# A change to a kernel

A Trainium2 kernel in Tile. Each change is traced through the code before it is run; then its result is given, and at the end why.

## The inputs

From the reference program:

~~~python
D_MODEL = 1024
BATCH = 1
SEQ = 256
DEPTH = 1
GRID_W = 64
CTX_LEN = 256
MIX_WIDTH = D_MODEL // 2
HEAD_DIM = 64
GQA_HEADS = MIX_WIDTH // HEAD_DIM
GQA_KV_HEADS = GQA_HEADS // 4
NA_HEADS = MIX_WIDTH // HEAD_DIM
NA_WIN_ROWS = 8
NA_WIN_COLS = 16
FOURIER_WIDTH = MIX_WIDTH
FOURIER_GROUPS = 4
FOURIER_GROUP_DIM = FOURIER_WIDTH // FOURIER_GROUPS
CONV_WIDTH = MIX_WIDTH
CONV_KERNEL = 31
N_BRANCHES = 4
N_EXPERTS = 16
N_EXPERT_GROUPS = 4
EXPERTS_PER_GROUP = N_EXPERTS // N_EXPERT_GROUPS
TOP_K = 2
EXPERT_FF = D_MODEL // 2
Q_BLOCK = 128
ROPE_THETA = 10000.0
EPS = 1e-6
ATTN_SCALE = HEAD_DIM ** -0.5
GQA_Q_WIDTH = GQA_HEADS * HEAD_DIM
GQA_KV_WIDTH = GQA_KV_HEADS * HEAD_DIM
NA_WIDTH = NA_HEADS * HEAD_DIM
PROJ_SIZES = (GQA_Q_WIDTH, GQA_KV_WIDTH, GQA_KV_WIDTH, NA_WIDTH, NA_WIDTH, NA_WIDTH,
              FOURIER_WIDTH, 2 * CONV_WIDTH, N_BRANCHES * D_MODEL)
PROJ_SPLITS = tuple(int(v) for v in np.cumsum(PROJ_SIZES)[:-1])
def setup_inputs(seed: int = 0) -> dict:
    key = jax.random.key(seed)
    ks = jax.random.split(key, 22)
    D = D_MODEL
    def nrm(k, shape, std):
        return jax.random.normal(k, shape, jnp.float32) * std
    return {
        "x": nrm(ks[0], (BATCH, SEQ, D), 1.0),
        "c": nrm(ks[1], (BATCH, D), 1.0),
        "ctx": nrm(ks[2], (BATCH, CTX_LEN, D), 1.0),
        "c_ctx": nrm(ks[3], (D,), 1.0),
        "w_mod": nrm(ks[4], (DEPTH, D, 6 * D), 0.5 * D ** -0.5),
        "b_mod": nrm(ks[5], (DEPTH, 6 * D), 0.02),
        "norm1_g": 1.0 + nrm(ks[6], (DEPTH, D), 0.02),
        "norm2_g": 1.0 + nrm(ks[7], (DEPTH, D), 0.02),
        "w_in": nrm(ks[8], (DEPTH, D, IN_WIDTH), D ** -0.5),
        "q_norm_g": 1.0 + nrm(ks[9], (DEPTH, HEAD_DIM), 0.02),
        "k_norm_g": 1.0 + nrm(ks[10], (DEPTH, HEAD_DIM), 0.02),
        "na_rpb": nrm(ks[11], (DEPTH, NA_HEADS, 2 * NA_WIN_ROWS - 1, 2 * NA_WIN_COLS - 1), 0.02),
        "conv_w": nrm(ks[12], (DEPTH, CONV_KERNEL, CONV_WIDTH), CONV_KERNEL ** -0.5),
        "conv_b": nrm(ks[13], (DEPTH, CONV_WIDTH), 0.01),
        "conv_norm_g": 1.0 + nrm(ks[14], (DEPTH, CONV_WIDTH), 0.02),
        "w_branch": nrm(ks[15], (DEPTH, N_BRANCHES, MIX_WIDTH, D), MIX_WIDTH ** -0.5),
        "w_out": nrm(ks[16], (DEPTH, D, D), D ** -0.5),
        "w_router": nrm(ks[17], (D, N_EXPERTS), D ** -0.5),
        "router_bias": nrm(ks[18], (N_EXPERTS,), 0.01),
        "w_expert_gu": nrm(ks[19], (DEPTH, N_EXPERTS, D, 2 * EXPERT_FF), D ** -0.5),
        "w_expert_down": nrm(ks[20], (DEPTH, N_EXPERTS, EXPERT_FF, D), EXPERT_FF ** -0.5),
        "final_norm_g": 1.0 + nrm(ks[21], (D,), 0.02),
    }
def setup_inputs(seed=0):
    import zlib
    import numpy as np
    out = dict(_drawn_inputs(seed))
    spreads = {}
    factors = {'norm1_g': 5.516,
     'q_norm_g': 5.938,
     'k_norm_g': 8.0,
     'na_rpb': 64.0,
     'conv_b': 28.343,
     'conv_norm_g': 38.879,
     'final_norm_g': 7.511,
     'norm2_g': 7.797,
     'router_bias': 3.606}
    for name, (base, spread) in spreads.items():
        noise = np.random.default_rng([zlib.crc32(name.encode()), seed]).standard_normal(out[name].shape)
        drawn = base * np.exp(spread * noise) if base else spread * noise
        out[name] = __import__('jax').numpy.asarray(drawn.astype(out[name].dtype))
    for name, factor in factors.items():
        out[name] = (out[name] * factor).astype(out[name].dtype)
    return out
~~~

## The kernel

This version passes the check below. Parts that the changes do not touch are left out, as marked.

~~~python
from contextlib import ExitStack
import numpy as np
import concourse.bass as bass
import concourse.tile as tile
from concourse import mybir
from concourse._compat import with_exitstack
F32 = mybir.dt.float32
F32R = mybir.dt.float32r
I32 = mybir.dt.int32
BF16 = mybir.dt.bfloat16
AF = mybir.ActivationFunctionType
ALU = mybir.AluOpType
AX = mybir.AxisListType
ET = mybir.EngineType
PSUM = bass.MemoryType.PSUM
P = 128
D = 1024
S = 256
NK = D // P
NT = S // P
HD = 64
NH = 8
MIX = 512
IN_W = 7936
NE = 16
FF = 512
CAP = 64
KC = 31
EPS = 1e-6
GRID_W = 64
NEG = -1.0e30
_PK = {}
# ... lines 33 to 40 left out
PKW = _off
@with_exitstack
def mixer_moe(ctx: ExitStack, tc: tile.TileContext, A, out, dbg=None):
    nc = tc.nc
    V, SC, G, PE = nc.vector, nc.scalar, nc.gpsimd, nc.tensor
    def dump(name, ap):
        if dbg is not None and name in dbg:
            nc.gpsimd.dma_start(dbg[name], ap)
    N_W, N_H = 4, 9
    cp = ctx.enter_context(tc.tile_pool(name="cp", bufs=1))
    small = ctx.enter_context(tc.tile_pool(name="small", bufs=4))
    wp = ctx.enter_context(tc.tile_pool(name="wp", bufs=N_W))
    hp = ctx.enter_context(tc.tile_pool(name="hp", bufs=N_H))
    banks = {}
    def set_banks(stack, name, **n):
        banks["pool"] = stack.enter_context(tc.tile_pool(name=name, bufs=1, space=PSUM))
        banks["n"] = n
    def pt(tag, name):
        return banks["pool"].tile([P, 512], F32, tag=tag, bufs=banks["n"][tag], name=name)
    def mm_t(name):
        return pt("mm", name)
    def sc_t(name):
        return pt("sc", name)
    def tr_t(name):
        return pt("tr", name)
    def o_t(name):
        return pt("o", name)
    pk = cp.tile([P, PKW], F32, name="pk")
    nc.scalar.dma_start(pk, A["pk"])
    def pks(n):
        o, w = _PK[n]
        return pk[:, o : o + w]
# ... lines 73 to 75 left out
    xs = cp.tile([P, NT, D], F32, name="xs")
    nc.scalar.dma_start(xs, A["x"].rearrange("(t p) d -> p t d", p=P))
    g1c = cp.tile([P, NK], F32, name="g1c")
    a1 = cp.tile([P, NK, 2], F32, name="a1")
    sh1 = cp.tile([P, NK, 2], F32, name="sh1")
    a2 = cp.tile([P, NK], F32, name="a2")
    sh2 = cp.tile([P, NK], F32, name="sh2")
    crow = cp.tile([P, NE], F32, name="crow")
    G2 = [cp.tile([P, 512], F32, name=f"G2_{i}") for i in range(2)]
    def rstd_of(dst, ssum, n, cols):
        G.tensor_scalar(dst, ssum, 1.0 / n, EPS, op0=ALU.mult, op1=ALU.add)
        G.tensor_tensor(dst, dst, mhalf[:, 0:1].to_broadcast([P, cols]) if cols > 2 else mhalf[:, :cols], op=ALU.pow)
    rp = ctx.enter_context(tc.tile_pool(name="rp", bufs=1))
    ident16 = rp.tile([P, P], BF16, name="ident16")
# ... lines 90 to 92 left out
    hl = phase_a.enter_context(tc.tile_pool(name="hl", bufs=6))
    mp = phase_a.enter_context(tc.tile_pool(name="mp", bufs=1))
    wr2 = mp.tile([P, NK, NE], F32, name="wr2")
    tri16 = mp.tile([P, P], BF16, name="tri16")
    ones16 = mp.tile([P, P], BF16, name="ones16")
    G.tensor_copy(tri16, pks("tri"))
    G.tensor_copy(ones16, ones)
    def big(name, dt=F32):
        return hp.tile([P, 2048], dt, tag="h", name=name)
    def t4(name, shape):
        n = int(np.prod(shape[1:]))
        t = mp.tile([P, 1152], F32, tag="t4", bufs=4, name=name)[:, :n]
        return t if len(shape) == 2 else t.rearrange("p (a b) -> p a b", a=shape[1])
    def t2(name, shape=(P, 512)):
        t = mp.tile([P, 512], F32, tag="t2", bufs=7, name=name)
        if len(shape) == 2:
            return t
        if len(shape) == 3:
            return t.rearrange("p (a b) -> p a b", a=shape[1])
        return t.rearrange("p (a b c) -> p a b c", a=shape[1], b=shape[2])
    cc = pks("cc").rearrange("p (k r) -> p k r", r=2)
    cth = small.tile([P, NK, 2], F32, name="cth", tag="cth", bufs=1)
    SC.activation(cth, cc, AF.Tanh, scale=0.5)
    csil = mp.tile([P, NK, 32], F32, name="csil")
    V.memset(csil, 0.0)
    V.scalar_tensor_tensor(cth, cth, 1.0, cc, op0=ALU.add, op1=ALU.mult)
    V.tensor_scalar_mul(csil[:, :, 0:2], cth, 0.5)
    bm = pks("bm").rearrange("p (s j b) -> p s j b", s=3, j=4)
    def mod_set(s, out):
        acc = pt("md", f"mod{s}")
        for k in range(NK):
            wm = wp.tile([P, 2048], F32, tag="w", name=f"wm{s}_{k}")
            nc.sync.dma_start(wm, A["w_mod"][k * P : (k + 1) * P, 2048 * s : 2048 * (s + 1)])
            for j in range(4):
                PE.matmul(acc[32 * j : 32 * j + 32, :], csil[:, k, :], wm[:, 512 * j : 512 * (j + 1)],
                          start=(k == 0), stop=(k == NK - 1))
            yield
        m = t2(f"m{s}")
        for h in range(2):
            (V.tensor_copy if h else SC.copy)(m[:, 256 * h : 256 * h + 256], acc[:, 256 * h : 256 * h + 256])
        t = tr_t(f"mt_{s}")
        for b in range(4):
            PE.transpose(t[:, 128 * b : 128 * (b + 1)], m[:, 128 * b : 128 * (b + 1)], ident)
        mt = small.tile([P, 4, 4, 2], F32, name=f"mc_{s}", tag="mc", bufs=2)
        V.tensor_tensor(mt.rearrange("p j b r -> p b j r"), t.rearrange("p (b j r) -> p b j r", b=4, j=4)[:, :, :, 0:2],
                        bm[:, s].rearrange("p j b -> p b j").unsqueeze(3).to_broadcast([P, 4, 4, 2]), op=ALU.add)
        out.append(mt)
    def mod_vec(i, dst):
        acc = mp.tile([P, D], F32, name=f"acc{i}", tag="macc", bufs=1)
        for k2 in range(NK // 2):
            wm = wp.tile([P, 2, D], F32, tag="w", name=f"wv{i}_{k2}")
            nc.sync.dma_start(wm, A["w_mod"][2 * P * k2 : 2 * P * (k2 + 1), D * i : D * (i + 1)]
                              .rearrange("(k p) n -> p k n", p=P))
            for k in (2 * k2, 2 * k2 + 1):
                for j in range(2):
                    s = slice(512 * j, 512 * j + 512)
                    if k == 0:
                        V.tensor_scalar_mul(acc[:, s], wm[:, k % 2, s], csil[:, k, 0:1])
                    else:
                        V.scalar_tensor_tensor(acc[:, s], wm[:, k % 2, s], csil[:, k, 0:1], acc[:, s],
                                               op0=ALU.mult, op1=ALU.add)
                yield
        t = pt("md", f"mt_{i}")
        for b in range(NK):
            PE.matmul(t[:, 2 * b : 2 * b + 2], acc[:, P * b : P * (b + 1)], ones[:, 0:2], start=True, stop=True)
        V.tensor_tensor(dst, t[:, : 2 * NK].rearrange("p (b r) -> p b r", r=2)[:, :, 0],
                        pks("bm")[:, NK * i : NK * (i + 1)], op=ALU.add)
    def row_of(t, col, m=P):
        for b in range(4):
            PE.matmul(t[:, P * b : P * (b + 1)], col[:, b : b + 1].to_broadcast([P, m]), ident, start=True, stop=True)
    def turned_norm(src, dst, xT, name):
        ssum = small.tile([P, NT], F32, name=f"ss{name}", tag="ss")
        for t in range(NT):
            SC.activation(xT[:, 1024 * t : 1024 * (t + 1)], src[:, t, :], AF.Square, accum_out=ssum[:, t : t + 1])
        rstd = small.tile([P, NT], F32, name=f"rs{name}", tag="rs")
        rstd_of(rstd, ssum, D, NT)
        for t in range(NT):
            V.tensor_scalar_mul(dst[:, t, :], src[:, t, :], rstd[:, t : t + 1])
        for kk in range(4):
            tp = tr_t(f"xtr{name}{kk}")
            for k2 in range(2):
                for t in range(NT):
                    PE.transpose(tp[:, 256 * k2 + 128 * t : 256 * k2 + 128 * (t + 1)],
                                 dst[:, t, (2 * kk + k2) * P : (2 * kk + k2 + 1) * P], ident)
            (SC.copy if kk % 2 else V.tensor_copy)(xT[:, 512 * kk : 512 * (kk + 1)], tp)
        return xT.rearrange("p (k t) -> p k t", k=NK)
    H = []
    def modulated(xT, r, name):
        hi = big(f"hhi{name}", F32R).rearrange("p (k t) -> p k t", k=NK)
        lo = big(f"hlo{name}", F32R).rearrange("p (k t) -> p k t", k=NK)
        for k in range(NK):
            f = xT[:, k, :]
# ... lines 185 to 202 left out
    def side_work():
        for every, first, steps, g in list(aside):
            if n_prod[0] >= first and n_prod[0] % every == 0:
                for _ in range(steps):
                    if next(g, "end") == "end":
                        aside[:] = [a for a in aside if a[3] is not g]
                        break
    def stream(src, kt, name, sub=V.tensor_tensor):
        raw = wp.tile([P, 2048], F32, tag="w", name=f"w_{name}")
        n = 2048 // kt
        nc.sync.dma_start(raw.rearrange("p (k n) -> p k n", k=kt), src.rearrange("(k p) n -> p k n", p=P))
        ws = []
        for q in range(2):
            s = slice(1024 * q, 1024 * (q + 1))
            w = [hl.tile([P, 1024], F32R, tag="hl", name=f"w{c}_{name}{q}") for c in "hl"]
            SC.copy(w[0], raw[:, s])
            sub(w[1], raw[:, s], w[0].bitcast(F32), op=ALU.subtract)
            ws.append([v.rearrange("p (k n) -> p k n", n=n) for v in w])
        return ws
    def product(src, kt, targets, name, ws=None):
        ws = ws or stream(src, kt, name)
        for dst, f in targets:
            for k in range(kt):
                w = ws[2 * k // kt]
                for wi, xi in ((0, 0), (0, 1), (1, 0)):
                    a, b = f(k, w[wi][:, k % (kt // 2), :], xi)
                    PE.matmul(dst, a, b, start=(k == 0 and wi + xi == 0), stop=(k == kt - 1 and wi == 1))
        n_prod[0] += 1
        side_work()
    def tok_major(X, t):
        return lambda k, w, xi: (X[xi][:, k, 128 * t : 128 * (t + 1)], w)
    def ch_major(X, ct):
        return lambda k, w, xi: (w[:, 128 * ct : 128 * (ct + 1)], X[xi][:, k, :])
    def in_cols(c0, name, kind, rs=(0,), ws=None):
        accs = [mm_t(f"{name}_{r}") for r in rs]
        targets = [(a[:, 256 * i : 256 * (i + 1)], kind(H[r], i)) for a, r in zip(accs, rs) for i in range(2)]
        product(A["w_in"][:, c0 : c0 + 256], NK, targets, name, ws)
        return accs
    def halves(acc):
        return acc.rearrange("p (c q) -> p c q", c=2)
    ws0 = stream(A["w_in"][:, :256], NK, "gq0", G.tensor_tensor)
    modulated(xlT, 0, "l")
# ... lines 245 to 247 left out
    for n in ("q", "k"):
        ccs = mp.tile([P, NT, HD], F32, name=f"rc{n}")
        sss = mp.tile([P, NT, HD], F32, name=f"rs{n}")
        G.tensor_tensor(ccs, ropec, pks(f"{n}g").unsqueeze(1).to_broadcast([P, NT, HD]), op=ALU.mult)
        G.tensor_tensor(sss, ropes, pks(f"{n}gs").unsqueeze(1).to_broadcast([P, NT, HD]), op=ALU.mult)
        rt[n] = (ccs, sss)
    def rest_of_mod():
# ... lines 255 to 258 left out
        V.tensor_tensor(wr2, wr, a2.unsqueeze(2).to_broadcast([P, NK, NE]), op=ALU.mult)
        t = pt("md", "crow")
        for k in range(NK):
            PE.matmul(t[:, :NE], sh2[:, k : k + 1].to_broadcast([P, P]), wr[:, k, :], start=(k == 0), stop=(k == NK - 1))
        V.tensor_copy(crow, t[:, :NE])
        yield
        yield from mod_vec(2, g1c)
        g2c = small.tile([P, NK], F32, name="g2c", tag="g2c", bufs=1)
# ... lines 267 to 273 left out
        yield
    aside.append((1, 2, 1, rest_of_mod()))
    def rope(dst, src, n, t, nh):
        ccs, sss = rt[n]
        b = lambda ap: ap.unsqueeze(1).to_broadcast([P, nh, ap.shape[-1]])
        tmp = mp.tile([P, nh, HD], F32, name=f"ropet_{n}{t}", tag=f"ropet{n}", bufs=1)
        V.tensor_tensor(tmp[:, :, 0::2], src[:, :, 1::2], b(sss[:, t, 0::2]), op=ALU.mult)
        V.tensor_tensor(tmp[:, :, 1::2], src[:, :, 0::2], b(sss[:, t, 1::2]), op=ALU.mult)
        V.tensor_tensor(src, src, b(ccs[:, t, :]), op=ALU.mult)
        V.tensor_tensor(dst, src, tmp, op=ALU.add)
    def head_rstd(dst, src, nh, name):
        sq = t2(f"sq_{name}")[:, : nh * HD].rearrange("p (h d) -> p h d", h=nh)
        SC.activation(sq, src, AF.Square)
        V.tensor_reduce(dst, sq, axis=AX.X, op=ALU.add)
        rstd_of(dst, dst, HD, nh)
    def split(hi, lo, src, scale=None):
        if scale is None:
            SC.copy(hi, src)
            V.tensor_sub(lo, src, hi.bitcast(F32))
        else:
            SC.activation(hi, src, AF.Copy, scale=scale)
            V.scalar_tensor_tensor(lo, src, scale, hi.bitcast(F32), op0=ALU.mult, op1=ALU.subtract)
    qG = big("qG", F32R).rearrange("p (a i q) -> p a i q", a=2, i=4)
    qs = mp.tile([P, NT, NH], F32, name="qs")
    gq = [in_cols(256 * c, f"gq{c}", tok_major, ws=None if c else ws0)[0] for c in range(2)]
    ctxs = big("ctxs").rearrange("p (t d) -> p t d", t=NT)
    nc.sync.dma_start(ctxs, A["ctx"].rearrange("(t p) d -> p t d", p=P))
    modulated(turned_norm(ctxs, ctxs, big("xTc"), "c"), 1, "c")
    for t in range(NT):
        qq = t2(f"qq{t}", (P, NH, HD))
        for c in range(2):
            SC.copy(qq[:, 4 * c : 4 * c + 4, :], gq[c][:, 256 * t : 256 * t + 256].rearrange("p (h d) -> p h d", h=4))
        head_rstd(qs[:, t, :], qq, NH, f"q{t}")
        G.tensor_scalar_mul(qs[:, t, :], qs[:, t, :], HD ** -0.5)
        qr = t2(f"qr{t}", (P, 4, 2, HD))
        for g in range(2):
            rope(qr[:, :, g, :], qq[:, 4 * g : 4 * g + 4, :], "q", t, 4)
        tp = tr_t(f"qtr{t}")
        for i in range(4):
            PE.transpose(tp[:, 128 * i : 128 * (i + 1)], qr[:, i].rearrange("p g d -> p (g d)"), ident)
        s = slice(128 * t, 128 * (t + 1))
        split(qG[:, 0, :, s], qG[:, 1, :, s], tp.rearrange("p (i q) -> p i q", i=4))
    kT = mp.tile([P, 2, 4, P], F32R, name="kT")
    vg = mp.tile([P, 4, P], F32, name="vg")
    gkv = in_cols(512, "gkv", tok_major, (0, 1))
    for r in range(2):
        for t in range(NT):
            kt = 2 * r + t
            acc = gkv[r][:, 256 * t : 256 * t + 256]
            SC.copy(vg[:, kt, :], acc[:, 128:256])
            kk = mp.tile([P, 2, HD], F32, name=f"kk{kt}", tag="kk", bufs=2)
            SC.copy(kk, acc[:, :128].rearrange("p (h d) -> p h d", h=2))
            kr = small.tile([P, 2], F32, name=f"kr{kt}", tag="kr")
            head_rstd(kr, kk, 2, f"k{kt}")
            kn = mp.tile([P, 2, HD], F32, name=f"kn{kt}", tag="kn", bufs=2)
            for h in range(2):
                V.tensor_scalar_mul(kk[:, h, :], kk[:, h, :], kr[:, h : h + 1])
            if r == 0:
                rope(kn, kk, "k", t, 2)
            else:
                V.tensor_tensor(kn, kk, pks("kg").unsqueeze(1).to_broadcast([P, 2, HD]), op=ALU.mult)
            tp = tr_t(f"ktr{kt}")
            PE.transpose(tp[:, :P], kn.rearrange("p h d -> p (h d)"), ident)
            split(kT[:, 0, kt, :], kT[:, 1, kt, :], tp[:, :P])
    CT = 4
    zp = t4("zp", (P, CT, S + KC - 1))
    G.memset(zp[:, :, 0 : KC // 2], 0.0)
    G.memset(zp[:, :, KC // 2 + S :], 0.0)
    tb = t4("tb", (P, CT, S))
    for c in range(2):
        acc, = in_cols(3328 + 256 * c, f"cb{c}", ch_major)
        SC.activation(tb[:, 2 * c : 2 * c + 2, :], halves(acc), AF.Tanh, scale=0.5)
    cv = t4("cv", (P, CT, S))
    convw = pks("convw").rearrange("p (c k) -> p c k", c=CT)
    for c in range(2):
        acc, = in_cols(2816 + 256 * c, f"ca{c}", ch_major)
        V.scalar_tensor_tensor(zp[:, 2 * c : 2 * c + 2, KC // 2 : KC // 2 + S], tb[:, 2 * c : 2 * c + 2, :], 1.0,
                               halves(acc), op0=ALU.add, op1=ALU.mult)
    def conv_taps():
        for ct in range(CT):
            V.tensor_scalar_mul(cv[:, ct, :], zp[:, ct, 0:S], convw[:, ct, 0:1])
            for j in range(1, KC):
                V.scalar_tensor_tensor(cv[:, ct, :], zp[:, ct, j : j + S], convw[:, ct, j : j + 1], cv[:, ct, :],
                                       op0=ALU.mult, op1=ALU.add)
                yield
            V.tensor_scalar(cv[:, ct, :], cv[:, ct, :], 0.5, pks("convb")[:, ct : ct + 1], op0=ALU.mult, op1=ALU.add)
    taps = conv_taps()
    aside.append((1, 0, 4, taps))
    def attention(name, q_of, k_of, v_of, scale_of, bias, y):
        yhi, ylo = y
        for m in range(NH // 2):
            PTs = []
            for hh in range(2):
                h = 2 * m + hh
                prs = [t2(f"p{name}{h}{t}") for t in range(NT)]
                if bias is not None:
                    for t in range(NT):
                        nc.gpsimd.dma_start(prs[t][:, :S], bias[h, P * t : P * (t + 1), :])
                PT = []
                for t in range(NT):
                    s = sc_t(f"s{name}{h}{t}")
                    for i, (a, b) in enumerate(((0, 0), (0, 1), (1, 0))):
                        PE.matmul(s, q_of(h, t, a), k_of(h, b), start=(i == 0), stop=(i == 2))
                    pr = prs[t]
                    if bias is not None:
                        V.tensor_tensor(s[:, :S], s[:, :S], pr[:, :S], op=ALU.add)
                    nm = small.tile([P, 1], F32, name=f"nm{name}{h}{t}", tag="nm")
                    V.tensor_reduce(nm, s, axis=AX.X, op=ALU.max, negate=True)
                    sc = scale_of(h, t)
                    if sc is not None:
                        G.tensor_scalar_mul(nm, nm, sc)
                    sm = small.tile([P, 1], F32, name=f"sm{name}{h}{t}", tag="sm")
                    SC.activation(pr, s, AF.Exp, bias=nm, scale=1.0 if sc is None else sc, accum_out=sm)
                    V.reciprocal(sm, sm)
                    V.tensor_scalar_mul(pr, pr, sm)
                    tp = tr_t(f"pt{name}{h}{t}")
                    for kt in range(4):
                        PE.transpose(tp[:, 128 * kt : 128 * (kt + 1)], pr[:, 128 * kt : 128 * (kt + 1)], ident)
                    pT = t2(f"PT{name}{h}{t}")
                    SC.copy(pT, tp)
                    PT.append(pT)
                PTs.append(PT)
            o = tr_t(f"o{name}{m}")
            for t in range(NT):
                for kt in range(4):
                    for hh in range(2):
                        PE.matmul(o[64 * hh : 64 * hh + 64, 128 * t : 128 * t + 128], v_of(2 * m + hh, kt),
                                  PTs[hh][t][:, 128 * kt : 128 * kt + 128], start=(kt == 0), stop=(kt == 3))
            split(yhi[:, m, :], ylo[:, m, :], o[:, :S])
    def new_y(n):
        y = big(f"y{n}", F32R).rearrange("p (a c t) -> p a c t", a=2, c=4)
        return y[:, 0], y[:, 1]
    kTn = [big(f"kTn{i}", F32R).rearrange("p (m k) -> p m k", m=4) for i in range(2)]
    for c in range(2):
        accs = in_cols(1280 + 256 * c, f"nk{c}", ch_major, (0, 1))
        for r in range(2):
            m, s = slice(2 * c, 2 * c + 2), slice(256 * r, 256 * r + 256)
            split(kTn[0][:, m, s], kTn[1][:, m, s], halves(accs[r]))
    vn = big("vn").rearrange("p (k c) -> p k c", k=4)
    for c in range(2):
        accs = in_cols(1792 + 256 * c, f"nv{c}", tok_major, (0, 1))
        for r in range(2):
            SC.copy(vn[:, 2 * r : 2 * r + 2, 256 * c : 256 * c + 256], halves(accs[r]))
    y0 = new_y(0)
    attention("g",
              lambda h, t, a: qG[64 * (h // 4) : 64 * (h // 4) + 64, a, h % 4, 128 * t : 128 * t + 128],
              lambda h, a: kT[64 * (h // 4) : 64 * (h // 4) + 64, a].rearrange("p k n -> p (k n)"),
              lambda h, kt: vg[:, kt, 64 * (h // 4) : 64 * (h // 4) + 64],
              lambda h, t: qs[:, t, h : h + 1], None, y0)
    dump("y0", y0[0].bitcast(F32))
    qN = big("qN", F32R).rearrange("p (a m q) -> p a m q", a=2, m=4)
    for c in range(2):
        acc, = in_cols(768 + 256 * c, f"nq{c}", ch_major)
        m = slice(2 * c, 2 * c + 2)
        split(qN[:, 0, m, :], qN[:, 1, m, :], halves(acc), HD ** -0.5)
    uf = t4("uf", (P, NT, MIX))
    for c in range(2):
        acc, = in_cols(2304 + 256 * c, f"fu{c}", tok_major)
        SC.copy(uf[:, :, 256 * c : 256 * c + 256], halves(acc))
    y1 = new_y(1)
    attention("n",
              lambda h, t, a: qN[64 * (h % 2) : 64 * (h % 2) + 64, a, h // 2, 128 * t : 128 * t + 128],
              lambda h, a: kTn[a][64 * (h % 2) : 64 * (h % 2) + 64, h // 2, :],
              lambda h, kt: vn[:, kt, 64 * h : 64 * h + 64],
              lambda h, t: None, A["bias"], y1)
    dump("y1", y1[0].bitcast(F32))
    def fourier():
        dft = t4("dft", (P, 1024))
        nc.sync.dma_start(dft, A["dft"][:, :1024])
        dfd = mp.tile([P, 256], F32, name="dfd")
        nc.sync.dma_start(dfd, A["dft"][:, 1024:])
        y = new_y(2)
        for g in range(4):
            acc = mm_t(f"fa{g}")
            for t in range(NT):
                PE.matmul(acc, uf[:, t, 128 * g : 128 * g + 128], dft[:, 512 * t : 512 * t + 512],
                          start=(t == 0), stop=(t == NT - 1))
            fa = t2(f"fa{g}s")
            SC.copy(fa, acc)
            o = tr_t(f"fy{g}")
            PE.matmul(o[:, :S], dfd[:, :128], fa[:, :256], start=True, stop=False)
            PE.matmul(o[:, :S], dfd[:, 128:], fa[:, 256:], start=False, stop=True)
            split(y[0][:, g, :], y[1][:, g, :], o[:, :S])
        dump("y2", y[0].bitcast(F32))
        return y
    def conv_post():
        for _ in taps:
            pass
        y = new_y(3)
        sq = big("csq")
        cvf = cv.rearrange("p c t -> p (c t)")
        SC.activation(sq[:, :1024], cvf, AF.Square)
        ss = tr_t("css")
        for t in range(NT):
            for ct in range(CT):
                PE.matmul(ss[:, 2 * t : 2 * t + 2], sq[:, 256 * ct + 128 * t : 256 * ct + 128 * t + 128],
                          ones[:, 0:2], start=(ct == 0), stop=(ct == CT - 1))
        rs = small.tile([P, NT], F32, name="crs", tag="rs")
        V.tensor_copy(rs, ss[:, 0:4].rearrange("p (t r) -> p t r", r=2)[:, :, 0])
        rstd_of(rs, rs, MIX, NT)
        bc = tr_t("cbc")
        for t in range(NT):
            PE.matmul(bc[:, 128 * t : 128 * t + 128], rs[:, t : t + 1].to_broadcast([P, P]), ident,
                      start=True, stop=True)
        hg = small.tile([P, CT], F32, name="chg", tag="chg", bufs=1)
        G.tensor_scalar_mul(hg, pks("convg"), 0.5)
        V.tensor_tensor(cv, cv, bc[:, :S].unsqueeze(1).to_broadcast([P, CT, S]), op=ALU.mult)
        th = sq[:, 1024:].rearrange("p (c t) -> p c t", c=CT)
        for ct in range(CT):
            SC.activation(th[:, ct, :], cv[:, ct, :], AF.Tanh, scale=hg[:, ct : ct + 1])
            V.scalar_tensor_tensor(cv[:, ct, :], th[:, ct, :], 1.0, cv[:, ct, :], op0=ALU.add, op1=ALU.mult)
            split(y[0][:, ct, :], y[1][:, ct, :], cv[:, ct, :], hg[:, ct : ct + 1])
        dump("y3", y[0].bitcast(F32))
        return y
    units = [(hp, "h")] * (N_H - 2) + [(wp, "w")] * N_W
    n_units = [0]
    W = {}
    def load_units(n):
        for _ in range(n):
            e, q = divmod(n_units[0], 6)
            pool, tag = units[n_units[0] % len(units)]
            n_units[0] += 1
            t = pool.tile([P, 2, 1024], F32, name=f"we{e}_{q}", tag=tag)
            src = A["w_gu"][e, 256 * q : 256 * (q + 1), :] if q < 4 else A["w_down"][e, 256 * (q - 4) : 256 * (q - 3), :]
            nc.sync.dma_start(t, src.rearrange("(k p) n -> p k n", p=P))
            W.setdefault(e, ([], []))[q // 4].extend([t[:, 0, :], t[:, 1, :]])
    merged = big("merged").rearrange("p (k t) -> p k t", k=NK)
    gp = phase_a.enter_context(tc.tile_pool(name="gp", bufs=3))
    for n, get in ((0, lambda: y0), (1, lambda: y1), (2, fourier), (3, conv_post)):
# ... lines 503 to 505 left out
        for half in range(2):
            gts = []
            for c in range(2):
                acc, = in_cols(3840 + 1024 * n + 512 * half + 256 * c, f"gl{n}{half}{c}", ch_major)
                gt = gp.tile([P, 512], F32, name=f"gt{n}{half}{c}", tag="gt")
                SC.activation(gt, acc, AF.Tanh, scale=0.5)
                gts.append(gt)
            zs = [mm_t(f"z{n}{half}{c}") for c in range(2)]
            product(A["w_branch"][n][:, 512 * half : 512 * half + 512], 4,
                    [(zs[dt // 2][:, 256 * (dt % 2) : 256 * (dt % 2) + 256], ch_major(y, dt)) for dt in range(4)],
                    f"br{n}{half}")
            for c in range(2):
                k0 = 4 * half + 2 * c
                mt = merged[:, k0 : k0 + 2, :].rearrange("p k t -> p (k t)")
                if n == 0:
                    V.scalar_tensor_tensor(mt, gts[c], 1.0, zs[c], op0=ALU.add, op1=ALU.mult)
                else:
                    V.scalar_tensor_tensor(gts[c], gts[c], 1.0, zs[c], op0=ALU.add, op1=ALU.mult)
                    G.tensor_tensor(mt, mt, gts[c], op=ALU.add)
# ... lines 525 to 527 left out
    aside.clear()
    mh = big("mh", F32R).rearrange("p (k t) -> p k t", k=NK)
    ml = big("ml", F32R).rearrange("p (k t) -> p k t", k=NK)
    for k in range(NK):
        split(mh[:, k, :], ml[:, k, :], merged[:, k, :], 0.5)
# ... lines 533 to 539 left out
    ssp = small.tile([P, NT, 4], F32, name="ssp", tag="ssp", bufs=1)
    for c in range(4):
        accs = [mm_t(f"wo{c}{t}") for t in range(NT)]
# ... lines 543 to 560 left out
    NG = 4
    N8 = NT * NG
    rstd = rp.tile([P, NT], F32, name="rstd2")
    V.tensor_reduce(rstd, ssp, axis=AX.X, op=ALU.add)
    rstd_of(rstd, rstd, D, NT)
    scr = rp.tile([P, NT, NE], F32, name="scr")
# ... lines 567 to 569 left out
    V.tensor_scalar(scr, scr, 1.0, None, op0=ALU.add)
# ... lines 571 to 573 left out
    sel = rp.tile([P, N8, 4], F32, name="sel")
# ... lines 575 to 577 left out
    def rank4(v, n, name):
        vi = v.unsqueeze(3).to_broadcast([P, n, 4, 4])
        vj = v.unsqueeze(2).to_broadcast([P, n, 4, 4])
        gt = rp.tile([P, n, 4, 4], F32, name=f"gt_{name}")
        eq = rp.tile([P, n, 4, 4], F32, name=f"eq_{name}")
        V.tensor_tensor(gt, vj, vi, op=ALU.is_gt)
        V.tensor_tensor(eq, vj, vi, op=ALU.is_equal)
        gf, ef = (v.rearrange("p n i j -> p (n i j)") for v in (gt, eq))
        V.tensor_tensor(ef, ef, low4[:, : 16 * n], op=ALU.mult)
        V.tensor_tensor(gf, gf, ef, op=ALU.add)
        rk = rp.tile([P, n, 4], F32, name=f"rk_{name}")
        V.tensor_reduce(rk, gt, axis=AX.X, op=ALU.add)
        return rk
    rk = rank4(sel, N8, "e")
    gsc = rp.tile([P, N8, 4], F32, name="gsc")
    V.scalar_tensor_tensor(gsc, rk, 1.5, sel, op0=ALU.is_lt, op1=ALU.mult)
    gsum = rp.tile([P, N8], F32, name="gsum")
    V.tensor_reduce(gsum, gsc, axis=AX.X, op=ALU.add)
    grk = rank4(gsum.rearrange("p (t g) -> p t g", t=NT), NT, "g")
    gsel = rp.tile([P, N8], F32, name="gsel")
    V.tensor_scalar(gsel, grk.rearrange("p t g -> p (t g)"), 0.5, None, op0=ALU.is_lt)
    mask = rp.tile([P, N8, 4], BF16, name="mask")
# ... lines 600 to 609 left out
    key = rp.tile([P, NT, NE], F32, name="key")
    V.tensor_tensor(key, cum[:, : NT * NE].rearrange("p (t e) -> p t e", t=NT), maskv, op=ALU.mult)
    key16 = rp.tile([P, NT, NE], BF16, name="key16")
    G.tensor_copy(key16, key)
    cnt = rp.tile([P, NE], I32, name="cnt")
# ... lines 615 to 622 left out
    gate = rp.tile([P, NT, NE], F32, name="gate")
    V.tensor_tensor(gate, maskv, scr, op=ALU.mult)
    gs = rp.tile([P, NT], F32, name="gs")
    V.tensor_reduce(gs, gate, axis=AX.X, op=ALU.add)
    V.reciprocal(gs, gs)
    V.tensor_tensor(gate, gate, gs.unsqueeze(2).to_broadcast([P, NT, NE]), op=ALU.mult)
# ... lines 629 to 635 left out
    def pinned(ins):
        return ins if free_order else tc.keep_in_program_order(ins)
    def mm(*a, **k):
        pinned(PE.matmul(*a, **k))
    def tr(*a):
        pinned(PE.transpose(*a))
    N_W2 = 5
    w2 = ctx.enter_context(tc.tile_pool(name="w2", bufs=N_W2))
    units += [(w2, "w2")] * N_W2
    ep = ctx.enter_context(tc.tile_pool(name="ep", bufs=2))
    def vt(tag, ov):
        return tag + "v" if ov else tag
    def onehot(e0, ne, blk, name, tag, bufs):
        res = []
        for t in range(NT):
            oh = ep.tile([P, ne, CAP], F32R, name=f"oh{name}{t}", tag=f"{tag}{t}", bufs=bufs)
            io = iota.unsqueeze(1).to_broadcast([P, ne, CAP])
            kb = key[:, t, e0 : e0 + ne].unsqueeze(2).to_broadcast([P, ne, CAP])
            if blk == 0:
                V.tensor_tensor(oh, io, kb, op=ALU.is_equal)
            else:
                V.scalar_tensor_tensor(oh[:, 0, :], iota, float(CAP * blk), kb[:, 0, :], op0=ALU.add, op1=ALU.is_equal)
            res.append(oh)
        return res
    def gather_step(hg, oh, k, name):
        if k % 4 == 0:
            hg.append(ep.tile([P, 4, 4 * CAP], F32, name=f"hg{name}{k}", tag="hg", bufs=3))
# ... lines 663 to 674 left out
    def gather_one(oh, name):
        rows = ep.tile([P, 2, 512], F32, name=f"rw{name}", tag="rwv", bufs=1)
# ... lines 677 to 685 left out
        hg = ep.tile([P, 2 * NK, CAP], F32, name=f"hg{name}", tag="y2v", bufs=1)
        tp = o_t(f"gt{name}")
# ... lines 688 to 695 left out
    def slot_gate(oh, i, e, name, ov=False):
        tp = (o_t if ov else tr_t)(f"gs{name}")
        for p in range(2):
            for t in range(NT):
                mm(tp[64 * p : 64 * p + 64, 0:2], oh[t][:, i, :].bitcast(F32),
                          gate[:, t, e : e + 1].to_broadcast([P, 2]), start=(t == 0), stop=(t == NT - 1))
        gsl = ep.tile([P, 1], F32, name=f"gsl{name}", tag=vt("gsl", ov), bufs=1 if ov else 4)
        V.tensor_copy(gsl, tp[:, 0:1])
        return gsl
    def turned(e0, e1, blk, name, ov=False):
        tp = (o_t if ov else tr_t)(f"ot{name}")
        for t in range(NT):
            for p, e in enumerate((e0, e1)):
                mm(tp[64 * p : 64 * p + 64, 128 * t : 128 * t + 128], key16[:, t, e : e + 1].to_broadcast([P, CAP]),
                          ident16, start=True, stop=True)
        ohT = ep.tile([P, S], F32R, name=f"oT{name}", tag=vt("oT", ov), bufs=1 if ov else 2)
        V.tensor_scalar(ohT, tp[:, :S], pks("slot")[:, blk : blk + 1], None, op0=ALU.is_equal)
        return ohT
    def up(hg_of, gu, name, ov=False, beside=lambda k: None):
        acc = (o_t if ov else mm_t)(f"gu{name}")
        for k in range(NK):
            wv = gu[k].rearrange("p (a j n) -> p a j n", a=2, j=2)
            for j in range(2):
                mm(acc[64 * j : 64 * j + 64, :].rearrange("p (a n) -> p a n", a=2), hg_of(k), wv[:, :, j, :],
                   start=(k == 0), stop=(k == NK - 1))
            beside(k)
        si = ep.tile([P, 256], F32, name=f"si{name}", tag=vt("si", ov), bufs=1)
        SC.activation(si, acc[:, :256], AF.Silu)
        V.tensor_tensor(si, si, acc[:, 256:], op=ALU.mult)
        return si
    def turned_hidden(hid, name, ov=False):
        tp = (o_t if ov else tr_t)(f"ht{name}")
        for c in range(2):
            tr(tp[:, 128 * c : 128 * c + 128], hid[:, 128 * c : 128 * c + 128], ident)
        hT = ep.tile([P, 2, 2, CAP], F32, name=f"hT{name}", tag=vt("hT", ov), bufs=1)
        V.tensor_copy(hT.rearrange("p c j s -> p (c j s)"), tp[:, :256])
        return hT
    def down_raw(hT, dn, flip, name, ov=False):
        y = (o_t if ov else mm_t)(f"y{name}")
        for f in range(4):
            for p in range(2):
                j = p ^ flip
                mm(y[64 * p : 64 * p + 64, :], hT[:, f % 2, f // 2, :], dn[f][:, 512 * j : 512 * j + 512],
                   start=(f == 0), stop=(f == 3))
        return y
    def down(hT, dn, gsl, flip, name):
        y = down_raw(hT, dn, flip, name)
        ys = ep.tile([P, 512], F32, name=f"ys{name}", tag="ys", bufs=1)
        V.scalar_tensor_tensor(ys, y, gsl, G2[flip], op0=ALU.mult, op1=ALU.mult)
        return ys
    def add_to_x(t, j, mms, name):
        o = sc_t(f"sc{name}{t}{j}")
        for i, (a, b) in enumerate(mms):
            mm(o, a, b, start=(i == 0), stop=(i == len(mms) - 1))
        ao = xs[:, t, 512 * j : 512 * j + 512]
        V.tensor_tensor(ao, ao, o, op=ALU.add)
    engs = [ET.PE, ET.DVE, ET.Activation]
    def overflow(e, blk, oh):
# ... lines 754 to 762 left out
        ys = ep.tile([P, 2, 512], F32, name=f"ys{n}", tag="rwv", bufs=1)[:, 0, :]
        y2 = ep.tile([P, 2, 512], F32R, name=f"y2{n}", tag="y2v", bufs=1)
# ... lines 765 to 781 left out
    def finish(i):
        flip = i % 2
        ys = down(hTs.pop(i), W[i][1], gates_.pop(i), flip, f"e{i}")
        if flip == 0:
            pairs[i // 2] = [ep.tile([P, 2, 512], F32R, name=f"y{n}{i}", tag=f"y{n}", bufs=1) for n in "hl"]
        yh, yl = pairs[i // 2]
        for p in range(2):
            r = slice(64 * p, 64 * p + 64)
            split(yh[r, p ^ flip, :], yl[r, p ^ flip, :], ys[r, :])
    def scatter(pair, t, j):
        add_to_x(t, j, [(ohTs[pair][j][:, 128 * t : 128 * t + 128], v[:, j, :]) for v in pairs[pair]], f"e{pair}")
    def turn_hidden(i):
        hTs[i] = turned_hidden(hids.pop(i), f"e{i}")
    def turn_pair(pair, j):
        ohTs.setdefault(pair, []).append(turned(2 * pair + j, 2 * pair + 1 - j, 0, f"e{pair}_{j}"))
    def new_group(e0):
        ohs[e0 // 4] = onehot(e0, 4, 0, f"g{e0}", "oh", 2)
        hgs[e0 // 4] = []
    def gate_of(i):
        gates_[i] = slot_gate(ohs[i // 4], i % 4, i, f"e{i}")
# ... lines 802 to 804 left out
    for i in range(NE):
# ... lines 806 to 810 left out
        if i % 4 == 3 and i + 1 < NE:
            new_group(i + 1)
            for k in range(NK):
                beside[k].append(lambda k=k: gather_step(hgs[g], ohs[g], k, f"g{i + 1}"))
        beside[1].append(lambda: gate_of(i))
        if i >= 1:
            beside[3].append(lambda: turn_hidden(i - 1))
        if i >= 3 and i % 2 == 1:
            for n in range(4):
                beside[(2, 4, 5, 7)[n]].append(lambda n=n: scatter((i - 3) // 2, n // 2, n % 2))
        if i >= 2 and i % 2 == 0:
            for j in range(2):
                beside[2 * j + 4].append(lambda j=j: turn_pair(i // 2 - 1, j))
        q, hg = i % 4, hgs[i // 4]
        hids[i] = up(lambda k: hg[k // 4][:, k % 4, CAP * q : CAP * q + CAP], W[i][0], f"e{i}",
                     beside=lambda k: [f() for f in beside[k]])
        if i >= 1:
            finish(i - 1)
# ... lines 829 to 841 left out
    last = wp.tile([P, 2048], F32, tag="w", name="last")
    fng = last[:, :D]
    nc.scalar.dma_start(fng, A["fng"].unsqueeze(0).to_broadcast([P, D]))
    fs = small.tile([P, NT], F32, name="fs", tag="ss")
    fr = small.tile([P, NT], F32, name="fr", tag="rs")
    fss = small.tile([P, NT, 2], F32, name="fss", tag="fss", bufs=1)
    for t in range(NT):
        SC.activation(last[:, D : D + 512], xs[:, t, :512], AF.Square, accum_out=fss[:, t, 0:1])
        V.scalar_tensor_tensor(last[:, D + 512 :], xs[:, t, 512:], 1.0, xs[:, t, 512:], op0=ALU.mult, op1=ALU.mult,
                               accum_out=fss[:, t, 1:2])
        V.tensor_tensor(fs[:, t : t + 1], fss[:, t, 0:1], fss[:, t, 1:2], op=ALU.add)
    rstd_of(fr, fs, D, NT)
    for t in range(NT):
        for h in range(2):
            s = slice(512 * h, 512 * h + 512)
            V.scalar_tensor_tensor(xs[:, t, s], xs[:, t, s], fr[:, t : t + 1], fng[:, s], op0=ALU.mult, op1=ALU.mult)
            (nc.sync if h else nc.scalar).dma_start(out[128 * t : 128 * t + 128, s], xs[:, t, s])
def _rope_tables():
    t = np.arange(S)
    row = (t // GRID_W).astype(np.float32)
    col = (t % GRID_W).astype(np.float32)
    n = HD // 4
    inv = (np.float32(10000.0) ** (-np.arange(n, dtype=np.float32) / np.float32(n))).astype(np.float32)
    ang = np.concatenate([row[:, None] * inv, col[:, None] * inv], axis=-1).astype(np.float32)
    c, s = np.cos(ang), np.sin(ang)
    cc = np.repeat(c, 2, axis=1)
    ss = np.stack([-s, s], axis=-1).reshape(S, HD)
    return cc.astype(np.float32), ss.astype(np.float32)
def _dft_tables():
    l = np.arange(S)
    a = 2.0 * np.pi * ((l[:, None] * l[None, :]) % S) / S
    d = np.arange(P)
    b = 2.0 * np.pi * ((d[:, None] * d[None, :]) % P) / P
    cl = np.concatenate([np.cos(a), np.sin(a)], axis=1) / np.sqrt(S)
    cl = cl.reshape(NT, P, 2 * S).transpose(1, 0, 2).reshape(P, -1)
    cd = np.concatenate([np.cos(b), -np.sin(b)], axis=1) / np.sqrt(P)
    return np.concatenate([cl, cd], axis=1).astype(np.float32)
def _cols(v):
    return np.asarray(v).reshape(-1, P).T
def layout(i):
    f = {k: np.asarray(v) for k, v in i.items()}
    rows = lambda v: np.broadcast_to(np.asarray(v)[None, :], (P, v.shape[0]))
    swap = lambda v: v.reshape(-1, 2)[:, ::-1].reshape(-1)
    cc, ss = _rope_tables()
    tab = lambda v: v.reshape(NT, P, HD).transpose(1, 0, 2).reshape(P, -1)
    qg, kg = f["q_norm_g"][0], f["k_norm_g"][0]
    parts = dict(
        cc=np.stack([_cols(f["c"][0]), _cols(f["c_ctx"])], axis=2).reshape(P, -1),
        n1g=_cols(f["norm1_g"][0]), n2g=_cols(f["norm2_g"][0]),
        ident=np.eye(P), convw=f["conv_w"][0].T.reshape(4, P, KC).transpose(1, 0, 2).reshape(P, -1),
        convb=_cols(f["conv_b"][0]), convg=_cols(f["conv_norm_g"][0]),
        ones=np.ones((P, P)), tri=np.triu(np.ones((P, P))),
        iota=rows(np.arange(1, CAP + 1)), ropec=tab(cc), ropes=tab(ss),
        qg=rows(qg), qgs=rows(swap(qg)), kg=rows(kg), kgs=rows(swap(kg)),
        wr=f["w_router"].reshape(NK, P, NE).transpose(1, 0, 2).reshape(P, -1), rb=rows(f["router_bias"]),
        low4=rows(np.tile(np.tril(np.ones((4, 4)), -1).reshape(-1), 8)), mhalf=np.full((P, 2), -0.5),
        bm=_cols(f["b_mod"][0]),
        slot=np.arange(P)[:, None] % CAP + 1 + CAP * np.arange(4)[None, :],
# ... lines 900 to 912 left out
    return dict(
        pk=pk, x=f["x"][0], ctx=f["ctx"][0], w_mod=f["w_mod"][0], w_in=f["w_in"][0],
        dft=_dft_tables(), bias=bias, w_branch=f["w_branch"][0], w_out=f["w_out"][0],
        w_gu=f["w_expert_gu"][0], w_down=f["w_expert_down"][0], fng=f["final_norm_g"],
    )
def kernel(**inputs):
    import concourse.bacc as bacc
    from concourse.bass_utils import run_bass_kernel_spmd
    nc = bacc.Bacc("TRN2", target_bir_lowering=False, num_devices=1)
    arrays, aps = {}, {}
    for n, a in layout(inputs).items():
        a = np.ascontiguousarray(a)
        arrays[f"in_{n}_dram"] = a
        aps[n] = nc.dram_tensor(f"in_{n}_dram", a.shape, mybir.dt.from_np(a.dtype), kind="ExternalInput").ap()
    out = nc.dram_tensor("out_0_dram", (S, D), F32, kind="ExternalOutput").ap()
    with tile.TileContext(nc) as tc:
        mixer_moe(tc, aps, out)
    r = run_bass_kernel_spmd(nc, [arrays], core_ids=[0])
    return np.asarray(r.results[0]["out_0_dram"]).reshape(1, S, D)
~~~

## The check

Each version is built for the chip and then run in the instruction-level simulator with its race detector on. The run must end, and the outputs must be finite and agree with the reference within bounds. A version can fail by a data race, a semaphore race, a deadlock, NaN or inf, wrong values, a read of memory that it has not written, or a refusal by the build. The simulator fills memory that was never written with NaN and refuses most reads of bytes that still belong to an earlier tile. Tile gives a tile its slot at its first write; tiles of one tag take their slots in the order in which the code first writes them, while other ready work may be reordered; a deadlock over slots is found when the kernel is built.

## Change 1, to the kernel above

~~~diff
--- before.py
+++ after.py
@@ -18,6 +18,7 @@
 S = 256
 NK = D // P
 NT = S // P
+HS = S // 2 + 1
 HD = 64
 NH = 8
 MIX = 512
@@ -99,12 +100,12 @@
     G.tensor_copy(ones16, ones)
     def big(name, dt=F32):
         return hp.tile([P, 2048], dt, tag="h", name=name)
-    def t4(name, shape):
+    def t4(name, shape, dt=F32):
         n = int(np.prod(shape[1:]))
-        t = mp.tile([P, 1152], F32, tag="t4", bufs=4, name=name)[:, :n]
+        t = mp.tile([P, 1152], dt, tag="t4", bufs=4, name=name)[:, :n]
         return t if len(shape) == 2 else t.rearrange("p (a b) -> p a b", a=shape[1])
-    def t2(name, shape=(P, 512)):
-        t = mp.tile([P, 512], F32, tag="t2", bufs=7, name=name)
+    def t2(name, shape=(P, 512), dt=F32, tag="t2", bufs=7):
+        t = mp.tile([P, 512], dt, tag=tag, bufs=bufs, name=name)
         if len(shape) == 2:
             return t
         if len(shape) == 3:
@@ -293,7 +294,12 @@
         else:
             SC.activation(hi, src, AF.Copy, scale=scale)
             V.scalar_tensor_tensor(lo, src, scale, hi.bitcast(F32), op0=ALU.mult, op1=ALU.subtract)
-    qG = big("qG", F32R).rearrange("p (a i q) -> p a i q", a=2, i=4)
+    def stacked(dst, lower, upper, eng):
+        for h in range(2):
+            own, other = slice(64 * h, 64 * h + 64), slice(64 - 64 * h, 128 - 64 * h)
+            eng[0](dst(h)[own], lower[own])
+            eng[1](dst(h)[other], upper[own])
+    qG = big("qG", F32R).rearrange("p (g i q) -> p g i q", g=2, i=4)
     qs = mp.tile([P, NT, NH], F32, name="qs")
     gq = [in_cols(256 * c, f"gq{c}", tok_major, ws=None if c else ws0)[0] for c in range(2)]
     ctxs = big("ctxs").rearrange("p (t d) -> p t d", t=NT)
@@ -311,9 +317,12 @@
         tp = tr_t(f"qtr{t}")
         for i in range(4):
             PE.transpose(tp[:, 128 * i : 128 * (i + 1)], qr[:, i].rearrange("p g d -> p (g d)"), ident)
-        s = slice(128 * t, 128 * (t + 1))
-        split(qG[:, 0, :, s], qG[:, 1, :, s], tp.rearrange("p (i q) -> p i q", i=4))
-    kT = mp.tile([P, 2, 4, P], F32R, name="kT")
+        qhl = [t2(f"q{v}{t}", (P, 4, P), F32R, "st", 2) for v in "hl"]
+        split(*qhl, tp.rearrange("p (i q) -> p i q", i=4))
+        stacked(lambda g: qG[:, g, :, 128 * t : 128 * (t + 1)], *qhl, (SC.copy, SC.copy))
+    kG = big("kG", F32R)
+    kT = kG[:, :1024].rearrange("p (g k n) -> p g k n", g=2, k=4)
+    kTl = kG[:, 1024:1536].rearrange("p (k n) -> p k n", k=4)
     vg = mp.tile([P, 4, P], F32, name="vg")
     gkv = in_cols(512, "gkv", tok_major, (0, 1))
     for r in range(2):
@@ -334,7 +343,9 @@
                 V.tensor_tensor(kn, kk, pks("kg").unsqueeze(1).to_broadcast([P, 2, HD]), op=ALU.mult)
             tp = tr_t(f"ktr{kt}")
             PE.transpose(tp[:, :P], kn.rearrange("p h d -> p (h d)"), ident)
-            split(kT[:, 0, kt, :], kT[:, 1, kt, :], tp[:, :P])
+            kh = mp.tile([P, P], F32R, name=f"kh{kt}", tag="kh", bufs=2)
+            split(kh, kTl[:, kt, :], tp[:, :P])
+            stacked(lambda g: kT[:, g, kt, :], kh, kh, (SC.copy, SC.copy))
     CT = 4
     zp = t4("zp", (P, CT, S + KC - 1))
     G.memset(zp[:, :, 0 : KC // 2], 0.0)
@@ -372,8 +383,8 @@
                 PT = []
                 for t in range(NT):
                     s = sc_t(f"s{name}{h}{t}")
-                    for i, (a, b) in enumerate(((0, 0), (0, 1), (1, 0))):
-                        PE.matmul(s, q_of(h, t, a), k_of(h, b), start=(i == 0), stop=(i == 2))
+                    for i in range(2):
+                        PE.matmul(s, q_of(h, t, i), k_of(h, i), start=(i == 0), stop=(i == 1))
                     pr = prs[t]
                     if bias is not None:
                         V.tensor_tensor(s[:, :S], s[:, :S], pr[:, :S], op=ALU.add)
@@ -389,9 +400,8 @@
                     tp = tr_t(f"pt{name}{h}{t}")
                     for kt in range(4):
                         PE.transpose(tp[:, 128 * kt : 128 * (kt + 1)], pr[:, 128 * kt : 128 * (kt + 1)], ident)
-                    pT = t2(f"PT{name}{h}{t}")
-                    SC.copy(pT, tp)
-                    PT.append(pT)
+                    SC.copy(pr, tp)
+                    PT.append(pr)
                 PTs.append(PT)
             o = tr_t(f"o{name}{m}")
             for t in range(NT):
@@ -408,52 +418,64 @@
         accs = in_cols(1280 + 256 * c, f"nk{c}", ch_major, (0, 1))
         for r in range(2):
             m, s = slice(2 * c, 2 * c + 2), slice(256 * r, 256 * r + 256)
-            split(kTn[0][:, m, s], kTn[1][:, m, s], halves(accs[r]))
+            khl = [t2(f"nk{v}{c}{r}", (P, 2, S), F32R, "st", 2) for v in "hl"]
+            split(*khl, halves(accs[r]))
+            stacked(lambda h: kTn[h][:, m, s], *khl, (SC.copy, SC.copy))
     vn = big("vn").rearrange("p (k c) -> p k c", k=4)
     for c in range(2):
         accs = in_cols(1792 + 256 * c, f"nv{c}", tok_major, (0, 1))
         for r in range(2):
             SC.copy(vn[:, 2 * r : 2 * r + 2, 256 * c : 256 * c + 256], halves(accs[r]))
+    def half(h, i):
+        return slice(64 * h, 64 * h + 64) if i else slice(0, P)
     y0 = new_y(0)
     attention("g",
-              lambda h, t, a: qG[64 * (h // 4) : 64 * (h // 4) + 64, a, h % 4, 128 * t : 128 * t + 128],
-              lambda h, a: kT[64 * (h // 4) : 64 * (h // 4) + 64, a].rearrange("p k n -> p (k n)"),
+              lambda h, t, i: qG[half(h // 4, i), h // 4, h % 4, 128 * t : 128 * t + 128],
+              lambda h, i: (kTl[half(h // 4, 1)] if i else kT[:, h // 4]).rearrange("p k n -> p (k n)"),
               lambda h, kt: vg[:, kt, 64 * (h // 4) : 64 * (h // 4) + 64],
               lambda h, t: qs[:, t, h : h + 1], None, y0)
     dump("y0", y0[0].bitcast(F32))
-    qN = big("qN", F32R).rearrange("p (a m q) -> p a m q", a=2, m=4)
+    qN = big("qN", F32R).rearrange("p (h m q) -> p h m q", h=2, m=4)
+    qNl = t4("qNl", (P, 4, S), F32R)
     for c in range(2):
         acc, = in_cols(768 + 256 * c, f"nq{c}", ch_major)
         m = slice(2 * c, 2 * c + 2)
-        split(qN[:, 0, m, :], qN[:, 1, m, :], halves(acc), HD ** -0.5)
+        qh = t2(f"nqh{c}", (P, 2, S), F32R, "st", 2)
+        split(qh, qNl[:, m, :], halves(acc), HD ** -0.5)
+        stacked(lambda h: qN[:, h, m, :], qh, qh, (SC.copy, SC.copy))
     uf = t4("uf", (P, NT, MIX))
     for c in range(2):
         acc, = in_cols(2304 + 256 * c, f"fu{c}", tok_major)
         SC.copy(uf[:, :, 256 * c : 256 * c + 256], halves(acc))
     y1 = new_y(1)
     attention("n",
-              lambda h, t, a: qN[64 * (h % 2) : 64 * (h % 2) + 64, a, h // 2, 128 * t : 128 * t + 128],
-              lambda h, a: kTn[a][64 * (h % 2) : 64 * (h % 2) + 64, h // 2, :],
+              lambda h, t, i: (qNl[half(h % 2, 1)] if i else qN[:, h % 2])[:, h // 2, 128 * t : 128 * t + 128],
+              lambda h, i: kTn[h % 2][half(h % 2, i), h // 2, :],
               lambda h, kt: vn[:, kt, 64 * h : 64 * h + 64],
               lambda h, t: None, A["bias"], y1)
     dump("y1", y1[0].bitcast(F32))
     def fourier():
-        dft = t4("dft", (P, 1024))
-        nc.sync.dma_start(dft, A["dft"][:, :1024])
+        dft = t4("dft", (P, 4 * HS))
+        nc.sync.dma_start(dft, A["dft"][:, : 4 * HS])
         dfd = mp.tile([P, 256], F32, name="dfd")
-        nc.sync.dma_start(dfd, A["dft"][:, 1024:])
+        nc.sync.dma_start(dfd, A["dft"][:, 4 * HS :])
         y = new_y(2)
         for g in range(4):
             acc = mm_t(f"fa{g}")
             for t in range(NT):
-                PE.matmul(acc, uf[:, t, 128 * g : 128 * g + 128], dft[:, 512 * t : 512 * t + 512],
+                PE.matmul(acc[:, : 2 * HS], uf[:, t, 128 * g : 128 * g + 128], dft[:, 2 * HS * t : 2 * HS * (t + 1)],
                           start=(t == 0), stop=(t == NT - 1))
             fa = t2(f"fa{g}s")
-            SC.copy(fa, acc)
+            SC.copy(fa[:, : 2 * HS], acc[:, : 2 * HS])
             o = tr_t(f"fy{g}")
-            PE.matmul(o[:, :S], dfd[:, :128], fa[:, :256], start=True, stop=False)
-            PE.matmul(o[:, :S], dfd[:, 128:], fa[:, 256:], start=False, stop=True)
-            split(y[0][:, g, :], y[1][:, g, :], o[:, :S])
+            for i in range(2):
+                PE.matmul(o[:, 256 * i : 256 * i + HS], dfd[:, 128 * i : 128 * i + 128], fa[:, HS * i : HS * (i + 1)],
+                          start=True, stop=True)
+            sn = t2(f"fs{g}")
+            SC.copy(sn[:, :HS], o[:, 256 : 256 + HS])
+            V.tensor_tensor(sn[:, 256 : 256 + HS], o[:, :HS], sn[:, :HS], op=ALU.add)
+            V.tensor_tensor(sn[:, 256 + HS : 512], o[:, HS - 2 : 0 : -1], sn[:, HS - 2 : 0 : -1], op=ALU.subtract)
+            split(y[0][:, g, :], y[1][:, g, :], sn[:, 256:])
         dump("y2", y[0].bitcast(F32))
         return y
     def conv_post():
@@ -872,8 +894,10 @@
     a = 2.0 * np.pi * ((l[:, None] * l[None, :]) % S) / S
     d = np.arange(P)
     b = 2.0 * np.pi * ((d[:, None] * d[None, :]) % P) / P
-    cl = np.concatenate([np.cos(a), np.sin(a)], axis=1) / np.sqrt(S)
-    cl = cl.reshape(NT, P, 2 * S).transpose(1, 0, 2).reshape(P, -1)
+    sn = np.sin(a)[:, :HS]
+    sn[:, HS - 1] = 0.0
+    cl = np.concatenate([np.cos(a)[:, :HS], sn], axis=1) / np.sqrt(S)
+    cl = cl.reshape(NT, P, 2 * HS).transpose(1, 0, 2).reshape(P, -1)
     cd = np.concatenate([np.cos(b), -np.sin(b)], axis=1) / np.sqrt(P)
     return np.concatenate([cl, cd], axis=1).astype(np.float32)
 def _cols(v):
~~~

### Trace

1. Hunks in order.
- `HS = 129`.
- `t4` and `t2` gain `dt`; `t2` gains `tag`, `bufs`.
- New `stacked`; `qG` axis 1 becomes the group `g`.
- q split goes into `qhl` (tag "st", 2 slots), then into `qG`. `kT` moves from `mp` into a new `big("kG")` (tag "h"), with `kTl`.
- k split goes into `kh` (tag "kh", 2 slots) and `kTl`.
- Score matmuls: 2 instead of 3.
- `pT` removed; `SC.copy(pr, tp)` writes over `pr`.
- NA keys go through `khl` ("st") into `kTn[h]`.
- New `half`, new operand lambdas, `qNl` (tag "t4"), `qh` ("st").
- `fourier`: 129 columns, new `sn` (tag "t2").
- `_dft_tables`: 2·HS columns per token tile.

2. `stacked`. For h=0, own=0:64 and other=64:128. For h=1, own=64:128 and other=0:64. `qG[:,g]` then holds hi of group g on its own partitions and lo on the other half. `kT[:,g]` holds `kh[own]` on both halves. Matmul i=0 uses `slice(0, P)`, K=128, and gives qhi·khi + qlo·khi. Matmul i=1 uses `qG[half(g,1)]` (hi) against `kTl[half(g,1)]`, both starting at partition 64g, and gives qhi·klo. The three old terms are present.
NA: `kTn[h]` is hi on own and lo on other, and `qN[:,h]` is hi twice, so i=0 gives qhi·khi + qhi·klo. For i=1, `qNl[own]` against `kTn[h%2][own]` gives qlo·khi. The sum is again complete.
All 128 partitions of each destination are written, and `kG[:, 1536:]` is never read.

3. New operands. `SC.copy(dst(h)[other], upper[own])` moves 64 partitions between starts 0 and 64, float32r in and out. The Trainium skill does not say whether ScalarE accepts this shift or a float32r input, so a refusal stays possible. Does matmul i=1 (64 rows) collide with i=0 (128 rows) in bank `s`? The Trainium skill (PSUM) names the collision for row tiles of one tiling mode; these two differ in mode and use overlapping rows. That case is not stated either, and it remains a possible fault only.

4. Tag "st", bufs 2. Trip t=0: `qh0`, `ql0` take both slots, `stacked` reads both on ScalarE, and both free. Trip t=1 reuses them, then `khl` four times, then `qh` twice. Each pair's last readers need only the pair and a destination already placed or placed in order, so two slots suffice. Tag "kh": one tile per kt, read only by `stacked`.

5. Tag "h", N_H=9, with `kG` added. Through attention "g": hhi/hlo "l" (2), `qG`, hhi/hlo "c" (2), `kG`, `kTn` (2), `vn`, `y0` make 10. Do they all live together? The "c" pair is last read by `in_cols(1792 + ..., tok_major, (0, 1))`; `vn` is the ninth tile; `y0` is first written in attention, after those matmuls can end. The count holds on the printed lines. The tile behind `xlT` and part of `modulated` are left out and not guessed at.

6. `SC.copy(pr, tp)`. `tp` is complete only after the four transposes that read `pr`, so the write follows the reads through the dependency on `tp`. `pr` now lives until the `o` matmuls: 4 tiles per m, against 7 slots, fewer than the earlier `prs` plus `pT`.

7. Tag "t4", `bufs=4`. First writes in code order: `zp` (`G.memset`), `tb` (`SC.activation`), `cv`, `qNl`, `uf`, `dft`: six tiles where the passing code had five. Last readers:
- `tb`: the two `ca` products, early, so it frees.
- `zp`: the last tap of `conv_taps`.
- `cv`: `conv_post`, branch n=3.
- `qNl`: matmul i=1 of every head in `attention("n")`.
- `uf`: `fourier`, branch n=2.
`cv` is first written in `conv_taps`, entered through `aside.append((1, 0, 4, taps))` at the first later product, `nk0`. Slots then hold `zp`, `tb`, `cv`. `qNl` takes the fourth. `uf` takes the slot of `tb`. Live at attention "n": `zp`, `cv`, `qNl`, `uf`, exactly 4.

8. `dft` is the sixth and needs `zp` or `qNl` to free. `qNl` frees at the end of attention "n", which needs nothing from `dft`. The DMA `nc.sync.dma_start(dft, ...)` sits in `fourier`, after branches 0 and 1. The Sync queue would stall only until attention "n" ends, and that depends on earlier loads. Tap progress: 120 yields at 4 per product; products nk 2, nv 2, nq 2, fu 2, and 6 per branch give 20 products, 80 taps, before `fourier`. So in traced order `zp` is still held, and `qNl` is likely the slot that `dft` receives. No cycle forms.

9. `fourier` shapes. `dft` has 4·129=516 columns ≤ 1152. The table is 2·258 + 256 = 772 columns; `dfd` takes 516:772, 256 wide. `acc[:, :258]` lies in one bank. `fa[:, :258]` is written and read as 0:129 and 129:258. Outputs: `o[:, 0:129]` and `o[:, 256:385]`. The second `start=True` clears the bank's bits, not data (the Trainium skill, PSUM), and nothing accumulates later, so `o[:, :129]` survives. These are plain fp32 operands; an odd output width of 129 is not covered by a rule the Trainium skill states, a small refusal risk.

10. Values. C[c,j]=Σ_d cos·A[d,j] and Sn[c,j]=−Σ_d sin·B[d,j], with A even and B odd under j→256−j. So y[j]=C[j]+Sn[j] for j=0..128, and y[256−j]=C[j]−Sn[j]. Destination `sn[:, 385:512]` has 127 columns for outputs 129..255. Source `127:0:-1` gives j=127..1, 127 elements; output 129 ↔ j=127, output 255 ↔ j=1. This matches. `sn[:, HS-1] = 0.0` replaces sin(π·l), which is zero in exact arithmetic. Reads of `sn[:, :129]` and writes at 256 and above are disjoint. `sn[:, 256:]` is fully written: 129+127=256. One PSUM input per VectorE instruction. The reversed access stays within 1..127.

11. PSUM `o`: ScalarE reads 256:385 and VectorE reads 0:129 of the same bank. Both VectorE instructions read `sn[:, :HS]`, which that copy writes, so they come after it.

12. SBUF space in `mp`, bytes per partition: "st" +2·2048, "kh" +2·512, old `kT` −2·4·128·4 = −4096. Net +1024. Pool totals are partly left out, so no sum can be formed; the growth is small.

13. Weighing. No fault certain on every schedule was found. Possible ones, in the order met: at build, 1 KiB more SBUF, the partition-shifted float32r copies, the negative steps, or a slot cycle on "h", whose count is tight and partly unprinted; at run time, the mixed 128-row and 64-row matmuls on one bank. The riskiest new access that can be traced is `uf` and `dft` sharing four "t4" slots with `qNl`, closed by `tb`'s last read in the `ca` loop and by `qNl`'s last read in `attention("n")`. The forecast is a pass.

Verdict before the run: it passes the check (chance of passing: 66 in 100).

### Result

The version passed the check.

## Why change 1 passed

A near version deadlocked:

~~~text
DeadlockException: Deadlock detected!
Tile ql0_445 (needed by I-447, InstTensorTensor from kernel.py::293) is waiting for a slot of tag 'st' of pool 'mp' (bufs=1); all of that tag's slots are held by qh0_444.
Tile ktr0_614 (needed by I-615, InstMatmult from kernel.py::345) is waiting for a slot of tag 'tr' of pool 'psA' (bufs=2); all of that tag's slots are held by qtr0_439, qtr1_472.
Tile kn2_658 (needed by I-661, InstTensorTensor from kernel.py::343) is waiting for a slot of tag 'kn' of pool 'mp' (bufs=2); all of that tag's slots are held by kn0_606, kn1_632.
[cut]
~~~

From that version to this one (the hunks that bear on the fault; 3 others are left out):

~~~diff
--- before.py
+++ after.py
@@ -318,7 +318,7 @@
         for i in range(4):
             PE.transpose(tp[:, 128 * i : 128 * (i + 1)], qr[:, i].rearrange("p g d -> p (g d)"), ident)
-        qhl = [t2(f"q{v}{t}", (P, 4, P), F32R, "st", 1) for v in "hl"]
+        qhl = [t2(f"q{v}{t}", (P, 4, P), F32R, "st", 2) for v in "hl"]
         split(*qhl, tp.rearrange("p (i q) -> p i q", i=4))
-        stacked(lambda g: qG[:, g, :, 128 * t : 128 * (t + 1)], *qhl, (G.tensor_copy, SC.copy))
+        stacked(lambda g: qG[:, g, :, 128 * t : 128 * (t + 1)], *qhl, (SC.copy, SC.copy))
     kG = big("kG", F32R)
     kT = kG[:, :1024].rearrange("p (g k n) -> p g k n", g=2, k=4)
@@ -420,7 +419,7 @@
         for r in range(2):
             m, s = slice(2 * c, 2 * c + 2), slice(256 * r, 256 * r + 256)
-            khl = [t2(f"nk{v}{c}{r}", (P, 2, S), F32R, "st", 1) for v in "hl"]
+            khl = [t2(f"nk{v}{c}{r}", (P, 2, S), F32R, "st", 2) for v in "hl"]
             split(*khl, halves(accs[r]))
-            stacked(lambda h: kTn[h][:, m, s], *khl, (G.tensor_copy, SC.copy))
+            stacked(lambda h: kTn[h][:, m, s], *khl, (SC.copy, SC.copy))
     vn = big("vn").rearrange("p (k c) -> p k c", k=4)
     for c in range(2):
~~~

The spot where the near version failed is tag "st". `split(*qhl, ...)` runs `SC.copy(hi, src)` and then `V.tensor_sub(lo, src, hi.bitcast(F32))`. The instruction that first writes `ql0` also reads `qh0`, so both tiles must hold a slot at once. The rule: a tile gets its slot at its first write, as the check says, and a slot frees only after the tile's last use, read or write.

The line that keeps it right is `qhl = [t2(..., F32R, "st", 2) for v in "hl"]`. With `"st", 1` the message shows the cycle: `ql0_445`, needed by I-447 (the `tensor_sub`), waits for the one slot held by `qh0_444`, and I-447 is itself a reader of `qh0`.

The other waits follow from this one. `qtr0` is the `src` of I-447 and `qtr1` likely waits behind it, so both "tr" slots stay held and `ktr0_614` gets none. `kn0` and `kn1` then wait for their transposes, which blocks `kn2_658`. The `khl` pair has the same shape and would likely block too; the message is cut before showing it.

The `split` of the `qhl` pair was safe in the earlier kernel because hi and lo were slices of one `qG` tile. The build finds this deadlock, so no program reaches a chip.

The trace in hindsight. Step 4 decided it: two "st" slots for a hi/lo pair. It missed that `V.tensor_sub` forces both to be live, and step 13 ranked "t4" as riskier. A false statement in step 4: `kh` "read only by `stacked`"; `V.tensor_sub` in `split` reads it too, harmlessly. Step 5 left out two printed "h" tiles, `ctxs` and `xTc`. They free before `vn` is written, so `vn` is the ninth live tile, not the ninth written, and the conclusion stands. Step 7 named the `ca` products as the last readers of `tb`; the readers are the `V.scalar_tensor_tensor` instructions that follow them. The other counts in steps 7 to 12 recompute correctly.

Step 5 rested on left-out lines (`xlT`, `modulated`); step 8's 20 products rested on where the left-out lines call `fourier`. The pass settles the build doubts: partition-shifted float32r copies, negative steps, width 129, SBUF space, "h" slots. The 128-row and 64-row matmuls on one bank are not run on a chip.

To carry over. When a change moves a hi/lo split into staging tiles of one pool tag, check whether the instruction that first writes one tile also reads another of that tag; `bufs` must cover every such tile at once.
